# A change to a kernel

A Trainium2 kernel in Tile. Each change is traced through the code before it is run; then its result is given, and at the end why.

## The inputs

From the reference program:

~~~python
D_MODEL = 1024
BATCH = 1
SEQ = 1024
DEPTH = 1
D_MIX = D_MODEL
SC_WIDTH = D_MIX // 4
SC_GROUPS = 4
SC_KERNEL = 3
GDN_WIDTH = D_MIX // 2
GDN_HEADS = 4
GDN_HEAD_DIM = GDN_WIDTH // GDN_HEADS
GDN_CONV = 4
GDN_CHUNK = 64
SB_WIDTH = D_MIX - SC_WIDTH - GDN_WIDTH
SB_HEADS = 4
SB_HEAD_DIM = SB_WIDTH // SB_HEADS
SB_BLOCK = 128
D_FF = 256 * ((8 * D_MODEL // 3 + 255) // 256)
FFN_CONV = 3
NORM_EPS = 1e-6
SPLIT_SIZES = (SC_WIDTH, SC_WIDTH, SC_WIDTH,
               GDN_WIDTH, GDN_WIDTH, GDN_WIDTH, GDN_WIDTH, GDN_HEADS, GDN_HEADS,
               SB_WIDTH, SB_WIDTH, SB_WIDTH)
D_IN_PROJ = 3 * SC_WIDTH + 4 * GDN_WIDTH + 2 * GDN_HEADS + 3 * SB_WIDTH
kernel_name = 'hymba_style_conv_gdn_stickbreaking_hybrid'
_drawn_inputs = setup_inputs
def setup_inputs(seed: int = 0) -> dict:
    key = jax.random.key(seed)
    ks = jax.random.split(key, 16)
    f32 = jnp.float32
    nrm = lambda k, shape: jax.random.normal(k, shape, f32)
    dt = jnp.exp(jax.random.uniform(ks[6], (DEPTH, GDN_HEADS), f32, np.log(1e-3), np.log(1e-1)))
    return {
        'x': nrm(ks[0], (BATCH, SEQ, D_MODEL)),
        'w_norm_mix': 1.0 + 0.02 * nrm(ks[1], (DEPTH, D_MODEL)),
        'w_mix_in': nrm(ks[2], (DEPTH, D_MODEL, D_IN_PROJ)) * D_MODEL ** -0.5,
        'w_sconv': nrm(ks[3], (DEPTH, SC_KERNEL, SC_WIDTH)) * SC_KERNEL ** -0.5,
        'w_gdn_conv': nrm(ks[4], (DEPTH, GDN_CONV, 3 * GDN_WIDTH)) * GDN_CONV ** -0.5,
        'gdn_a_log': jnp.log(jax.random.uniform(ks[5], (DEPTH, GDN_HEADS), f32, 1.0, 16.0)),
        'gdn_dt_bias': dt + jnp.log(-jnp.expm1(-dt)),
        'w_gdn_norm': 1.0 + 0.02 * nrm(ks[7], (DEPTH, GDN_HEAD_DIM)),
        'w_mix_out': nrm(ks[8], (DEPTH, D_MIX, D_MODEL)) * D_MIX ** -0.5,
        'w_norm_ffn': 1.0 + 0.02 * nrm(ks[9], (DEPTH, D_MODEL)),
        'w_ffn_up': nrm(ks[10], (DEPTH, D_MODEL, 2 * D_FF)) * D_MODEL ** -0.5,
        'w_ffn_conv': nrm(ks[11], (DEPTH, FFN_CONV, 2 * D_FF)) * FFN_CONV ** -0.5,
        'w_ffn_down': nrm(ks[12], (DEPTH, D_FF, D_MODEL)) * D_FF ** -0.5,
        'w_norm_final': 1.0 + 0.02 * nrm(ks[13], (D_MODEL,)),
    }
def setup_inputs(seed=0):
    import zlib
    import numpy as np
    out = dict(_drawn_inputs(seed))
    spreads = {}
    factors = {'w_gdn_norm': 7.349, 'w_norm_ffn': 4.347, 'w_norm_final': 2.742}
    for name, (base, spread) in spreads.items():
        noise = np.random.default_rng([zlib.crc32(name.encode()), seed]).standard_normal(out[name].shape)
        drawn = base * np.exp(spread * noise) if base else spread * noise
        out[name] = __import__('jax').numpy.asarray(drawn.astype(out[name].dtype))
    for name, factor in factors.items():
        out[name] = (out[name] * factor).astype(out[name].dtype)
    return out
~~~

## The kernel

This version passes the check below. Parts that the changes do not touch are left out, as marked.

~~~python
from contextlib import ExitStack
import concourse.bass as bass
import concourse.tile as tile
from concourse import mybir
from concourse._compat import with_exitstack
from concourse.masks import make_identity
F32 = mybir.dt.float32
F32R = mybir.dt.float32r
AF = mybir.ActivationFunctionType
ALU = mybir.AluOpType
PSUM = bass.MemoryType.PSUM
DRAM = bass.MemoryType.DRAM
P = 128
L = 1024
D = 1024
KT = D // P
NB = L // P
GH = 4
SH = 4
FF = 2816
NF = FF // P
NU = NF // 2
PO = [h * NU + i for i in range(NU) for h in range(2)]
EPS = 1e-6
NEG = -1e30
_OFF = dict(scb=0, scc=256, sch=512, gq=768, gk=1280, gv=1792, gz=2304, gab=2816, sq=2824, sk=3080, sv=3336)
CM = [("sq", 0), ("sk", 0), ("gk", 0), ("gk", 1), ("gk", 2), ("gk", 3), ("gq", 0), ("sq", 1), ("sk", 1),
      ("gq", 1), ("gq", 2), ("gq", 3), ("gv", 0), ("gz", 0), ("gv", 1), ("gv", 2),
      ("gz", 1), ("gv", 3), ("gz", 2), ("gz", 3),
      ("scc", 0), ("sch", 0), ("scc", 1), ("sch", 1), ("scb", 0), ("scb", 1)]
C_WN = 0
C_WG = C_WN + KT
C_SC = C_WG + 1
C_GC = C_SC + 2 * 3
C_FC = C_GC + 12 * 4
C_AL = C_FC + 44 * 3
C_DT = C_AL + 4
C_N = C_DT + 4
X_AT = (1, 3, 4, 5)
R_SB0 = (1.323, 7)
R_GATE = (0.111, 8)
R_SB1 = (1.008, 70)
R_DEC = (0.471, 71)
R_P1 = (0.291, 80)
R_INV = (0.532, 110)
R_REST = (1.728, 155)
R_MO = 1.98
LB = 3
AHEAD = 8
DN_AHEAD = 6
DN_TAIL = 4
DN_HP = 100
HP = 10
@with_exitstack
def trunk(ctx: ExitStack, tc: tile.TileContext, xT, x, cst, wcm, wsv, wout, wnf, wup, wdn, wfin, out):
    nc = tc.nc
    sb = ctx.enter_context(tc.tile_pool(name="sb", bufs=1))
    dr = ctx.enter_context(tc.tile_pool(name="dr", bufs=1, space=DRAM))
    BUFS = dict(x8=8, e8=8, at=2, cv=4, s2=9, wr=2, wh=2, wl=2)
    def T(shape, dt, tag, name, bufs=None):
        return sb.tile(shape, dt, tag=tag, name=name, bufs=bufs or BUFS.get(tag, 1))
    def x8(shape, name, dt=F32):
        return T(shape, dt, "x8", name)
    def e8(shape, name, dt=F32):
        return T(shape, dt, "e8", name)
    def cv(name, dt=F32, tag="cv"):
        return T([P, 1024], dt, tag, name)
    def s2(name, dt=F32, shape=(P, 520)):
        return T(list(shape), dt, "s2", name)
    def small(shape, name, bufs=1):
        return T(shape, F32, name, name, bufs=bufs)
    def f32(ap):
        return ap.bitcast(F32)
    def copy(out_, in_, scale=None):
        if scale is None:
            nc.scalar.activation(out_, in_, AF.Copy)
        else:
            nc.scalar.activation(out_, in_, AF.Copy, scale=scale)
    def tt(eng, out_, a, b, op):
        eng.tensor_tensor(out_, a, b, op=op)
    def stt(out_, a, s, b, op0, op1):
        nc.vector.scalar_tensor_tensor(out_, a, s, b, op0=op0, op1=op1)
    mul, add, sub = ALU.mult, ALU.add, ALU.subtract
    ck = small([P, C_N], "ck")
    nc.scalar.dma_start(ck, cst)
    ident = small([P, P], "ident")
    make_identity(nc, ident)
# ... lines 88 to 97 left out
    kscr = dr.tile([GH, P, L], F32, name="kscr")
    qscr = dr.tile([GH, P, L], F32, name="qscr")
    vscr = dr.tile([GH, P, L], F32, name="vscr")
    zscr = dr.tile([GH, P, L], F32, name="zscr")
    gscr = dr.tile([NB * GH, P], F32, name="gscr")
    yscr = dr.tile([KT, P, L], F32, name="yscr")
    x2scr = dr.tile([NB, P, D], F32, name="x2scr")
    gst = dr.tile([NU, P, 7, 512], F32, name="gst")
    pp = ctx.enter_context(tc.tile_pool(name="psa", bufs=1, space=PSUM))
    ctx.enter_context(tc.manual_schedule(engines={mybir.EngineType.PE}))
    def mm(name):
        return pp.tile([P, 1024], F32, tag="mm", name=name, bufs=2)
    def ms(name):
        return pp.tile([P, 512], F32, tag="ms", name=name, bufs=4)
    def split_w(raw, shape, name, tags):
        h = T(shape, F32R, tags[0], name + "h")
        l = T(shape, F32R, tags[1], name + "l")
        copy(h, raw)
        tt(nc.gpsimd, l, raw, f32(h), sub)
        return h, l
    def load_w(src, shape, name, tags=("wh", "wl")):
        raw = T(shape, F32, "wr", name)
        nc.sync.dma_start(raw, src)
        return split_w(raw, shape, name, tags)
    xh, xl = [], []
    for i in range(KT // 2):
        xh.append(x8([P, 2, L], f"xh{i}", F32R))
        xl.append(x8([P, 2, L], f"xl{i}", F32R))
    def load_xT(k, parts=1):
        raw = cv(f"xT{k}")
        wn = ck[:, C_WN + k:C_WN + k + 1]
        w = L // parts
        for i in range(parts):
            t = slice(i * w, (i + 1) * w)
            nc.sync.dma_start(raw[:, t], xT[k * P:(k + 1) * P, t])
            h, l = xh[k // 2][:, k % 2, t], xl[k // 2][:, k % 2, t]
            copy(h, raw[:, t], scale=wn)
            stt(l, raw[:, t], wn, f32(h), mul, sub)
    def mm_cm(ps, w_h, w_l, k, first, last):
        for th in range(2):
            nc.tensor.matmul(ps[th], lhsT=w_h, rhs=xh[k // 2][:, k % 2, th * 512:(th + 1) * 512], start=first, stop=False)
        for th in range(2):
            nc.tensor.matmul(ps[th], lhsT=w_h, rhs=xl[k // 2][:, k % 2, th * 512:(th + 1) * 512], start=False, stop=False)
        for th in range(2):
            nc.tensor.matmul(ps[th], lhsT=w_l, rhs=xh[k // 2][:, k % 2, th * 512:(th + 1) * 512], start=False, stop=last)
    ssq = small([P, NB], "ssq")
    def load_x(i):
        xt = e8([P, 2, D], f"xs{i}")
        nc.sync.dma_start(xt, x[2 * i * P:(2 * i + 2) * P, :].rearrange("(a p) d -> p a d", p=P))
        return xt
    def square(i, xt):
        for a in range(2):
            nc.scalar.activation(xt[:, a, :], xt[:, a, :], AF.Square, accum_out=ssq[:, 2 * i + a:2 * i + a + 1])
    rstd = small([P, NB], "rstd")
    rb = T([P, L], F32, "rb", "rb")
    def stats():
        nc.scalar.activation(rstd, ssq, AF.Sqrt, bias=eps, scale=1.0 / D)
        nc.vector.reciprocal(rstd, rstd)
        diag = cv("diag")
        for i in range(NB):
            nc.vector.tensor_scalar(diag[:, i * P:(i + 1) * P], ident, rstd[:, i:i + 1], None, op0=mul)
        for th in range(2):
            pr = ms(f"prb{th}")
            nc.tensor.matmul(pr, lhsT=ones, rhs=diag[:, th * 512:(th + 1) * 512], start=True, stop=True)
            copy(rb[:, th * 512:(th + 1) * 512], pr)
# ... lines 163 to 181 left out
    def scaled(ps, name):
        p = cv(name)
        if len(ps) == 1:
            tt(nc.vector, p, ps[0], rb, mul)
        else:
            for th in range(2):
                s = slice(th * 512, (th + 1) * 512)
                tt(nc.vector, p[:, s], ps[th], rb[:, s], mul)
        return p
    def conv(p, name, w, taps):
        acc = cv(name)
        copy(acc, p, scale=w[:, taps - 1:taps])
        for s in range(1, taps):
            stt(acc[:, s:], p[:, :L - s], w[:, taps - 1 - s:taps - s], acc[:, s:], mul, add)
        return acc
    def silu_to(p, sg, dst):
        nc.scalar.activation(sg, p, AF.Sigmoid)
        tt(nc.gpsimd, p, p, sg, mul)
        nc.sync.dma_start(dst, p)
    qa, kk_, ql = {}, {}, e8([P, 2, L], "ql", F32R)
    scp = {}
    def halves(r):
        return slice(64 * r, 64 * r + 64), slice(64 - 64 * r, 128 - 64 * r)
    def epilogue(kind, j, ps):
        n = f"{kind}{j}"
        if kind == "scb":
            a = scp["conv", j]
            tt(nc.vector, a, ps[0], a, mul)
            nc.sync.dma_start(yscr[j], a)
            return
        finish(kind, j, scaled(ps, "p_" + n))
# ... lines 213 to 235 left out
        elif kind in ("scc", "sch"):
# ... lines 237 to 244 left out
    def get_w(idx):
        if idx not in wts:
            kind, j = CM[idx]
            wts[idx] = load_w(wcm[idx], [P, 1024], f"w{kind}{j}")
        return wts[idx]
    def dense(first, last):
        for idx in range(first, last):
            kind, j = CM[idx]
# ... lines 253 to 265 left out
        ws = [load_w(wsv[:, 4 * c:4 * c + 4, :], [P, 4, 264], f"wsv{c}") for c in range(2)]
# ... lines 267 to 277 left out
    def sv_mm(pv, w, k0, i):
        t = slice(i * P, (i + 1) * P)
        for k in range(k0, k0 + 4):
            w_h, w_l = w[0][:, k % 4, :], w[1][:, k % 4, :]
            h, l = xh[k // 2][:, k % 2, t], xl[k // 2][:, k % 2, t]
            nc.tensor.matmul(pv[:, 0:264], lhsT=h, rhs=w_h, start=k == 0, stop=False)
            nc.tensor.matmul(pv[:, 0:264], lhsT=h, rhs=w_l, start=False, stop=False)
            nc.tensor.matmul(pv[:, 0:264], lhsT=l, rhs=w_h, start=False, stop=k == KT - 1)
    def sv_out(pv, i):
        r = rstd[:, i:i + 1]
        dst = vst[i // 4][:, i % 4, :].rearrange("p (h two d) -> p h two d", h=SH, two=2)
        src = pv[:, 0:256].rearrange("p (h d) -> p h d", h=SH)
        copy(dst[:, :, 0, :], src, scale=r)
        stt(dst[:, :, 1, :], src, r, f32(dst[:, :, 0, :]), mul, sub)
        copy(gab[:, i, :], pv[:, 256:264], scale=r)
    PIECES = []
# ... lines 294 to 334 left out
        at = T([P, 4, 2, P], F32R, "at", "at" + nm)
# ... lines 336 to 344 left out
        at = sbs[i][0]
# ... lines 346 to 364 left out
        first, last = j * per, (j + 1) * per
# ... lines 366 to 418 left out
    def load_blk(dst, scr, n):
        nc.sync.dma_start(dst, scr[:, :, n * P:(n + 1) * P].rearrange("h p c -> p h c"))
    def v4(t):
        return t[:, 0:512].rearrange("p (h c) -> p h c", h=GH)
    def load_gf(dst, n, m):
        nc.sync.dma_start(dst, gscr[n * GH:(n + m) * GH, :].rearrange("(o h) c -> o (h c)", o=1).broadcast_to([P, m * GH * P]))
    def decay(g, n):
        for h in range(GH):
            stt(g[:, h, :], g[:, h, :], Gc[:, n, h:h + 1], maskadd, sub, ALU.min)
    def bc(ap, m=P):
        return ap.unsqueeze(2).broadcast_to([P, GH, m])
    def decays():
        for n in range(0, NB, 4):
            ut = e8([P, 4, GH, P], f"U{n}")
            U.append(ut)
            load_gf(ut.rearrange("p m h c -> p (m h c)"), n, 4)
            yield
            for m in range(4):
                decay(ut[:, m], n + m)
                yield
            nc.scalar.activation(ut, ut, AF.Exp)
            yield
    def prep1():
        kbs = {}
        def load_k(n):
            kbs[n] = v4(s2(f"kb{n}"))
            load_blk(kbs[n], kscr, n)
# ... lines 446 to 472 left out
    def inverse():
# ... lines 474 to 476 left out
        X = Xf.rearrange("p (i j) -> p i j", i=32)
# ... lines 478 to 494 left out
    QB = [(slice(64 * p, 64 * p + 32), slice(64 * p + 32, 64 * p + 64)) for p in range(2)]
# ... lines 496 to 519 left out
        py = ms(f"py{n}")
# ... lines 521 to 548 left out
        m2 = e8([P, 4, GH, P], f"m2{n}")
        at, dec, eg, kd = (m2[:, i] for i in range(4))
# ... lines 551 to 586 left out
    S = {}
# ... lines 588 to 599 left out
        p2 = ms(f"p2{n}")
# ... lines 601 to 622 left out
                nc.tensor.matmul(o, lhsT=s["at"][:, h, :], rhs=vn[:, h, :], start=False, stop=h == GH - 1)
            else:
                nc.tensor.matmul(o, lhsT=s["at"][:, h, :], rhs=vn[:, h, :], start=True, stop=True)
# ... lines 626 to 630 left out
        nc.scalar.activation(f, f, AF.Exp, scale=-0.5)
        on = s["on"] = v4(s2(f"on{n}"))
        tt(nc.vector, on, v4(po), bc(f), mul)
        yield
    def post(n):
        s = st[n]
        pt = ms(f"pyt{n}")
        for h in range(GH):
            nc.tensor.transpose(out=pt[:, h * P:(h + 1) * P], in_=s["on"][:, h, :], identity=ident)
        y = v4(s2(f"yg{n}"))
        stt(y, v4(pt), ck[:, C_WG:C_WG + 1], s["zb"], mul, mul)
        done.add(("post", n))
        nc.sync.dma_start(yscr[2:6, :, n * P:(n + 1) * P].rearrange("h p c -> p h c"), y)
    def adv(gen, steps=1):
        for _ in range(steps):
            with tc.high_priority(offset=HP):
                if next(gen, "end") == "end":
                    return False
        return True
    def weave(main, *others):
        credit = [0.0] * len(others)
        for step, _ in enumerate(main):
            for i, (g, rate, first) in enumerate(others):
                credit[i] += rate if step >= first else 0
                while credit[i] >= 1:
                    credit[i] -= 1
                    adv(g)
    def chained(*gens):
        for g in gens:
            yield from g
    def after(ready, gen):
        while not ready():
            yield
        yield from gen
    def mark(what):
        done.add(what)
        yield
    def set_log_exp():
        tc.keep_in_program_order(nc.scalar.preload_act_table_set("natural_log_exp_and_others"))
    def gdn_rest():
        while 19 not in done:
# ... lines 672 to 674 left out
        nc.scalar.activation(snk, snk, AF.Exp, scale=0.5)
# ... lines 676 to 699 left out
    def load_wo(k):
        t = x8([P, 2, D], f"wo{k}", F32R)
        h, l = t[:, 0, :], t[:, 1, :]
        raw = T([P, D], F32, "wr", f"wor{k}")
        nc.sync.dma_start(raw, wout[k * P:(k + 1) * P, :])
        copy(h, raw)
        tt(nc.gpsimd if k % 2 else nc.vector, l, raw, f32(h), sub)
        wo[k] = (h, l)
    def last_pair():
        idx = (len(CM) - 2, len(CM) - 1)
        pts = [mm(f"pd{i}") for i in idx]
        for k in range(KT):
            for i, pt in zip(idx, pts):
                w_h, w_l = get_w(i)
                mm_cm([pt[:, 0:512], pt[:, 512:1024]], w_h[:, k * P:(k + 1) * P], w_l[:, k * P:(k + 1) * P], k, k == 0, k == KT - 1)
                yield
            if k % 2 == 1 and k < KT - 1:
                load_wo(k - 1)
                load_wo(k)
# ... lines 719 to 721 left out
        load_wo(KT - 1)
    early = [(CM[t], scaled([g1[t]] if t < 2 else g1ps[2], f"p_{CM[t][0]}{CM[t][1]}")) for t in range(3)]
    def finish_early():
        for (kind, j), p in early:
            finish(kind, j, p)
            yield
    sb0, sb1 = sb_attention(0), sb_attention(1)
    rest = after(lambda: "t0" in done, gdn_rest())
    weave(chained(sv_gab(), dense(3, len(CM) - 2), last_pair()),
          (finish_early(), 0.5, 1),
          (sb0, *R_SB0),
          (gdn_gates(), *R_GATE),
          (sb1, *R_SB1),
          (decays(), *R_DEC),
          (chained(prep1(), mark("p1")), *R_P1),
          (after(lambda: "p1" in done, chained(inverse(), prep2(0), mark("t0"))), *R_INV),
          (rest, *R_REST))
    wnb = T([P, D], F32, "rb", "wnb")
    nc.sync.dma_start(wnb, wnf.broadcast_to([P, D]))
    mo = {}
    def mo_load(n):
        while ("post", n) not in done:
            assert adv(rest)
        yr = cv(f"yr{n}").rearrange("p (k t) -> p k t", k=KT)
        yl = yr.bitcast(F32R)
        xr = cv(f"xr{n}")
        yh = [s2(f"yh{n}{a}", F32R)[:, 0:512].rearrange("p (k t) -> p k t", k=4) for a in range(2)]
        for lo, hi in ((2, 8), (0, 2)) if n == 0 else ((0, 8),):
            nc.sync.dma_start(yr[:, lo:hi, :], yscr[lo:hi, :, n * P:(n + 1) * P].rearrange("k p t -> p k t"))
            for a in range(2):
                b, e = max(lo, 4 * a), min(hi, 4 * a + 4)
                if b < e:
                    h = yh[a][:, b - 4 * a:e - 4 * a, :]
                    copy(h, yr[:, b:e, :])
                    tt(nc.vector, yl[:, b:e, :], yr[:, b:e, :], f32(h), sub)
        nc.sync.dma_start(xr, x[n * P:(n + 1) * P, :])
        mo[n] = (xr, yh, yl, mm(f"pmo{n}"))
    def mo_mm(n, ks):
        xr, yh, yl, po = mo[n]
        for k in ks:
            h, l = yh[k // 4][:, k % 4, :], yl[:, k, :]
            wh_, wl_ = wo[k]
            first, last = k == (2 if n == 0 else 0), k == (1 if n == 0 else KT - 1)
            for c in range(2):
                nc.tensor.matmul(po[:, c * 512:(c + 1) * 512], lhsT=h, rhs=wh_[:, c * 512:(c + 1) * 512], start=first, stop=False)
            for c in range(2):
                nc.tensor.matmul(po[:, c * 512:(c + 1) * 512], lhsT=h, rhs=wl_[:, c * 512:(c + 1) * 512], start=False, stop=False)
# ... lines 769 to 771 left out
    HALF = D // 2
    FAC = {}
    H2_TAG = ("wr", "wr", "wh", "wh", "wl", "wl", "at", "at")
    def mo_ep(n):
        xr, _, _, po = mo[n]
        tt(nc.vector, xr, xr, po, add)
        h2 = cv(f"h2{n}", tag=H2_TAG[n])
        q2 = small([P, 1], "q2", bufs=2)
        nc.scalar.activation(h2, xr, AF.Square, accum_out=q2)
        nc.scalar.activation(q2, q2, AF.Sqrt, bias=eps, scale=1.0 / D)
        nc.vector.reciprocal(q2, q2)
        stt(h2, xr, q2, wnb, mul, mul)
        nc.sync.dma_start(x2scr[n], xr)
        mo[n] = h2
    def factor(what, n, src, tile_of):
        if what not in FAC:
            FAC[what] = [tile_of([P, 4, HALF], f"f{what}{a}", F32R) for a in "hl"]
        ph = ms(f"ph{what}{n}")
        for k in range(4):
            nc.tensor.transpose(out=ph[:, k * P:(k + 1) * P], in_=src[:, k * P:(k + 1) * P], identity=ident)
        t = slice(n * P, (n + 1) * P)
        dh, dl = (f[:, :, t] for f in FAC[what])
        phv = ph.rearrange("p (k t) -> p k t", k=4)
        copy(dh, phv)
        tt(nc.vector, dl, phv, f32(dh), sub)
    LO, HI = slice(0, HALF), slice(HALF, D)
    def mo_tr(n):
        h2 = mo[n]
        if n < NB // 2:
            factor("B11", n, h2[:, LO], e8)
            factor("B21", n, h2[:, HI], e8)
            return
        m = n - NB // 2
        h1 = mo[m]
        tt(nc.gpsimd, h1[:, LO], h2[:, LO], h1[:, LO], sub)
        factor("T1", m, h1[:, LO], e8)
        factor("B22", m, h2[:, HI], e8)
        tt(nc.gpsimd, h2[:, LO], h2[:, HI], h2[:, LO], sub)
        tt(nc.gpsimd, h2[:, HI], h2[:, HI], h1[:, LO], sub)
        tt(nc.gpsimd, h1[:, HI], h1[:, HI], h2[:, HI], sub)
    def mo_late(what, last=None):
        for m in range(NB // 2 - 1) if last is None else (last,):
            h1, h2 = mo[m], mo[m + NB // 2]
            factor(what, m, {"T2": h2[:, HI], "T3": h2[:, LO], "T4": h1[:, HI]}[what], x8)
    raws, ops, acc_of = {}, {}, {}
    OP_TAGS = ("s2",) * 4 + ("wh", "wl", "wr") * 2
    n_ops = [0]
    def op_tile(name):
        tag = OP_TAGS[n_ops[0] % len(OP_TAGS)]
        n_ops[0] += 1
        if tag == "s2":
            return [s2(name + a, F32R)[:, 0:HALF] for a in "hl"]
        t = T([P, 2, HALF], F32R, tag, name)
        return [t[:, 0, :], t[:, 1, :]]
    up_tiles = {}
    def up_load(i):
        if i < NF and i not in raws:
            if i == 0:
                raws[i] = [cv(f"wu{i}{a}") for a in range(2)]
            else:
                if not up_tiles:
                    up_tiles["raw"] = x8([P, 2, D], "wu")
                    up_tiles["sum"] = x8([P, 4, HALF], "ws")
                raws[i] = [up_tiles["raw"][:, a, :] for a in range(2)]
            for a in range(2):
                nc.sync.dma_start(raws[i][a], wup[2 * i + a])
    sums = {}
    def up_sum(i, what):
        if i == 0:
            if not sums:
                t = T([P, 2, HALF], F32, "rb", "ws0")
                sums.update({(0, "S1"): t[:, 0, :], (0, "S2"): t[:, 1, :], (0, "S4"): t[:, 0, :], (0, "S3"): t[:, 1, :]})
            return sums[0, what]
        return up_tiles["sum"][:, ("S1", "S2", "S4", "S3").index(what), :]
    def up_op(i, what):
        up_load(i)
        g, v = raws[i]
        a11, a12, a21, a22 = g[:, LO], g[:, HI], v[:, LO], v[:, HI]
        h, l = op_tile(f"{what}_{i}")
        src = {"A11": a11, "A12": a12, "A22": a22}.get(what)
        if src is None:
            src = up_sum(i, what)
            if what == "S1":
                tt(nc.gpsimd, src, a21, a22, add)
            elif what == "S2":
                tt(nc.vector, src, up_sum(i, "S1"), a11, sub)
            elif what == "S4":
                tt(nc.vector, src, a12, up_sum(i, "S2"), sub)
            else:
                tt(nc.gpsimd, src, a11, a21, sub)
        copy(h, src)
        tt(nc.vector if what != "A22" else nc.gpsimd, l, src, f32(h), sub)
        ops[i, what] = h, l
    def product(o, i, what, fac, first):
        h, l = ops.pop((i, what))
        bh, bl = FAC[fac]
        for k in range(4):
            wk = slice(k * P, (k + 1) * P)
            for j, (w, b) in enumerate(((h, bh), (h, bl), (l, bh))):
                nc.tensor.matmul(o, lhsT=w[:, wk], rhs=b[:, k, :], start=first and k + j == 0, stop=k == 3 and j == 2,
                                 skip_group_check=not first)
    G = [None]
    def left(u, g, v):
        a11, a21, a12, a22 = g[:, LO], g[:, HI], v[:, LO], v[:, HI]
        s1 = s2(f"ls{u}")[:, 0:HALF]
        nc.sync.dma_start(gst[u, :, 0, :], a11)
        nc.sync.dma_start(gst[u, :, 1:3, :], v.rearrange("p (a t) -> p a t", a=2))
        tt(nc.gpsimd, s1, a21, a22, add)
        tt(nc.gpsimd, a21, a11, a21, sub)
        tt(nc.gpsimd, a11, s1, a11, sub)
        tt(nc.gpsimd, a12, a12, a11, sub)
        nc.sync.dma_start(gst[u, :, 6, :], s1)
        nc.sync.dma_start(gst[u, :, 3:5, :], g.rearrange("p (a t) -> p a t", a=2))
        nc.sync.dma_start(gst[u, :, 5, :], a12)
    class Pair:
        def __init__(self, i):
            self.i = i
            self.x = mm(f"pu{i}")[:, 0:HALF]
            self.u, self.v = (cv(f"u{a}{i}", tag="at" if i % 2 else "cv") for a in "gv")
        def p1(self):
            product(self.x, self.i, "A11", "B11", True)
            copy(self.u[:, LO], self.x)
        def p2(self):
            y = ms(f"py{self.i}")
            product(y, self.i, "A12", "B21", True)
            tt(nc.vector, self.u[:, LO], y, self.u[:, LO], add)
        def p5(self):
            self.z = ms(f"pz{self.i}")
            product(self.z, self.i, "S1", "T1", True)
            copy(self.v[:, HI], self.z)
        def p6(self):
            product(self.x, self.i, "S2", "T2", False)
            copy(self.u[:, HI], self.x)
        def p3(self):
            product(self.z, self.i, "S4", "B22", False)
            tt(nc.vector, self.u[:, HI], self.z, self.u[:, HI], add)
        def p7(self):
            product(self.x, self.i, "S3", "T3", False)
            tt(nc.vector, self.v[:, HI], self.x, self.v[:, HI], add)
        def p4(self):
            product(self.x, self.i, "A22", "T4", False)
            copy(self.v[:, LO], self.x)
        def conv(self, half):
            src = (self.u, self.v)[half]
            t = 2 * self.i + half
            acc = cv(f"ua{t}")
            w = ck[:, C_FC + t * 3:C_FC + t * 3 + 3]
            copy(acc, src, scale=w[:, 2:3])
            stt(acc[:, 1:], src[:, :L - 1], w[:, 1:2], acc[:, 1:], mul, add)
            stt(acc[:, 2:], src[:, :L - 2], w[:, 0:1], acc[:, 2:], mul, add)
            if half == 0:
                nc.scalar.activation(acc, acc, AF.Silu)
                self.g = acc
            else:
                if self.i % 2 == 0:
                    G[0] = T([P, L], F32, "rb", f"g{self.i}")
                    tt(nc.vector, G[0], self.g, acc, mul)
                else:
                    g = self.v if self.i < NF - 1 else e8([P, L], f"g{self.i}")
                    tt(nc.vector, g, self.g, acc, mul)
                    left(self.i // 2, G[0], g)
    def out_proj():
        mo_load(0)
        for n in range(NB):
            if n + 1 < NB:
                mo_load(n + 1)
            yield from mo_mm(n, (2, 3, 4, 5, 6, 7, 0, 1) if n == 0 else range(KT))
            mo_ep(n)
            if n > 0:
                mo_tr(n - 1)
    weave(out_proj(), (rest, R_MO, 0))
    SEQ = [(i, w) for i in range(NF) for w in (("A11", "A12", "S1", "S2", "S4", "S3") if i == 0 else ("A11", "S1", "S2", "A12", "S4", "S3")) + ("A22",)]
    used, made = [0], [0]
    def ahead(n=1, far=AHEAD):
        used[0] += n
        while made[0] < min(len(SEQ), used[0] + far):
            up_op(*SEQ[made[0]])
            made[0] += 1
    ahead(0, 4)
    prev = Pair(0)
    prev.p1()
    mo_late("T2")
    prev.p2()
    mo_tr(NB - 1)
    mo_late("T2", NB // 2 - 1)
    mo_late("T3")
    mo_late("T3", NB // 2 - 1)
    mo_late("T4")
    mo_late("T4", NB // 2 - 1)
    ahead(2)
    prev.p5()
    ahead()
    prev.p6()
    ahead()
    prev.p3()
    ahead()
    prev.p7()
    ahead()
    for i in range(1, NF):
        pr = Pair(i)
        pr.p1()
        ahead()
        pr.p5()
        ahead()
        prev.p4()
        ahead()
        prev.conv(0)
        pr.p6()
        ahead()
        prev.conv(1)
        pr.p2()
        ahead()
        pr.p3()
        ahead()
        pr.p7()
        ahead()
        prev = pr
    wfb = T([P, D], F32, "rb", "wfb")
    nc.sync.dma_start(wfb, wfin.broadcast_to([P, D]))
    q3 = small([P, 2, NB], "q3")
    NT = NB // 2
    ORDER = ("P1", "P5", "P6", "P3", "P7", "P2", "P4")
    LEFT = dict(P1=0, P2=1, P4=2, P6=3, P7=4, P3=5, P5=6)
    RIGHT = dict(P1=(0, None, 0), P5=(1, (0, 1, 0), 0), P6=(3, (0, 3, 0), 0), P3=(None, None, 3), P7=(None, (1, 3, 1), 1),
                 P2=(2, None, 2), P4=(None, (2, 2, 0), 2))
    wq = [(x8 if u < 2 or u > 5 else e8)([P, 4, 512], f"wd{u}") for u in range(NU)]
    xq = {}
    DN_TAGS = (("wh", "wl"), ("wr", "wh"), ("wl", "wr"), ("cv", "cv"), ("cv", "cv"), None, ("at", "at"))
    dn_ops = {}
    def dn_tiles(name):
        tags = DN_TAGS[dn_made[0] % len(DN_TAGS)]
        if tags is None:
            t = T([P, 4, 512], F32R, "x8", name)
            return [t[:, 2 * i:2 * i + 2, :] for i in range(2)]
        return [T([P, 2, 512], F32R, tag, name + tag) for tag in tags]
    def dn_split(t, src):
        copy(t[:, 0, :], src)
        tt(nc.vector, t[:, 1, :], src, f32(t[:, 0, :]), sub)
        return t[:, 0, :], t[:, 1, :]
    def dn_quarter(u, q):
        r = u + (q // 2) * NU
        nc.sync.dma_start(wq[u][:, q, :], wdn[r * P:(r + 1) * P, (q % 2) * 512:(q % 2) * 512 + 512])
    def dn_op(what, u):
        q, made_, use = RIGHT[what]
        if q is not None:
            dn_quarter(u, q)
        raw = s2(f"ga{what}{u}")[:, 0:512]
        nc.sync.dma_start(raw, gst[u, :, LEFT[what], :])
        if made_:
            o, a, b = made_
            tt(nc.vector, wq[u][:, o, :], wq[u][:, a, :], wq[u][:, b, :], sub)
        tb, ta = dn_tiles(f"{what}{u}")
        dn_ops[what, u] = dn_split(tb, wq[u][:, use, :]) + dn_split(ta, raw)
    DSEQ = [(w, u) for w in ORDER for u in range(NU)]
    dn_made = [0]
    def dn_ahead(n):
        while dn_made[0] < min(len(DSEQ), n):
            dn_op(*DSEQ[dn_made[0]])
            dn_made[0] += 1
    def dn_mm(o, what, u, t, first):
        bh, bl, ah, al = dn_ops[what, u]
        tk = slice(t * P, (t + 1) * P)
        for j, (a, b) in enumerate(((ah, bh), (ah, bl), (al, bh))):
            nc.tensor.matmul(o, lhsT=a[:, tk], rhs=b, start=first and u == 0 and j == 0, stop=u == NU - 1 and j == 2,
                             skip_group_check=not first)
    def dn_x2(a, c):
        xq[a, c] = e8([P, NT, 512], f"x3{a}{c}")
        nc.sync.dma_start(xq[a, c], x2scr[NT * a:NT * a + NT, :, c * 512:(c + 1) * 512].rearrange("t p d -> p t d"))
    def dn_add(o, dst, src, t):
        tt(nc.vector, xq[dst][:, t, :], o[t], xq[src][:, t, :], add)
    def dn_sq(a, c, t):
        jk = s2(f"y{a}{c}_{t}")[:, 0:512]
        nc.scalar.activation(jk, xq[a, c][:, t, :], AF.Square, accum_out=q3[:, c, NT * a + t:NT * a + t + 1])
    def dn_first(a, c, t):
        dn_sq(a, c, t)
        tt(nc.gpsimd, xq[a, c][:, t, :], xq[a, c][:, t, :], wfb[:, c * 512:(c + 1) * 512], mul)
    def dn_last(a, c, t):
        dn_sq(a, c, t)
        n = NT * a + t
        r = small([P, 1], "r3", bufs=4)
        tt(nc.vector, r, q3[:, 0, n:n + 1], q3[:, 1, n:n + 1], add)
        nc.scalar.activation(r, r, AF.Sqrt, bias=eps, scale=1.0 / D)
        nc.vector.reciprocal(r, r)
        e, d = xq[a, 1 - c][:, t, :], xq[a, c][:, t, :]
        copy(e, e, scale=r)
        stt(d, d, r, wfb[:, c * 512:(c + 1) * 512], mul, mul)
        nc.sync.dma_start(out[n * P:(n + 1) * P, (1 - c) * 512:(2 - c) * 512], e)
        nc.sync.dma_start(out[n * P:(n + 1) * P, c * 512:(c + 1) * 512], d)
    def evacuate(what, o, t):
        if what == "P1":
            dn_add(o, (0, 0), (0, 0), t)
        elif what == "P5":
            dn_add(o, (1, 1), (1, 1), t)
        elif what == "P6":
            dn_add(o, (0, 1), (0, 1), t)
        elif what == "P3":
            dn_add(o, (0, 1), (0, 1), t)
            dn_first(0, 1, t)
        elif what == "P7":
            dn_add(o, (1, 1), (1, 1), t)
            dn_first(1, 1, t)
        elif what == "P2":
            dn_add(o, (0, 0), (0, 0), t)
            dn_last(0, 0, t)
        else:
            dn_add(o, (1, 0), (1, 0), t)
            dn_last(1, 0, t)
    dn_ahead(4)
    X = [ms(f"pdx{t}") for t in range(NT)]
    for c in ((0, 0), (1, 1), (0, 1)):
        dn_x2(*c)
    Z, late = None, []
    for i, what in enumerate(ORDER):
        if what in ("P5", "P2"):
            big = [mm(f"pdz{what}{a}") for a in range(2)]
            Z = [big[t // 2][:, (t % 2) * 512:(t % 2) * 512 + 512] for t in range(NT)]
        o = X if what in ("P1", "P6", "P7", "P4") else Z
        first = what in ("P1", "P5", "P2")
        tail = DN_TAIL if what == "P4" else 0
        for u in range(NU - tail):
            for t in range(NT):
                dn_mm(o[t], what, u, t, first)
            if i == 0 and u == 0:
                with tc.high_priority(offset=DN_HP):
                    prev.p4()
                    prev.conv(0)
                    prev.conv(1)
                dn_x2(1, 0)
            if late:
                evacuate(*late.pop(0))
            dn_ahead(i * NU + u + 1 + DN_AHEAD)
        if tail == 0:
            late = [(what, o, t) for t in range(NT)]
        for t in range(NT if tail else 0):
            for u in range(NU - tail, NU):
                dn_mm(o[t], what, u, t, first)
            evacuate(what, o, t)
def kernel(x, w_norm_mix, w_mix_in, w_sconv, w_gdn_conv, gdn_a_log, gdn_dt_bias, w_gdn_norm,
# ... lines 1110 to 1117 left out
    def pack(w, cols):
        return con(np.stack([w[:, c:c + P].reshape(KT, P, P).transpose(1, 0, 2).reshape(P, KT * P) for c in cols]))
    sv = np.concatenate([wi[:, _OFF["sv"]:_OFF["sv"] + 256], wi[:, _OFF["gab"]:_OFF["gab"] + 8]], axis=1)
    rep = lambda a: np.repeat(f(a)[0][None, :], P, axis=0)
    up_cols = [c for i in PO for c in (i * P, FF + i * P)]
    fc = f(w_ffn_conv)[0]
    cst = np.concatenate([
        f(w_norm_mix)[0].reshape(KT, P).T,
        f(w_gdn_norm)[0][:, None],
        f(w_sconv)[0].reshape(3, 2, P).transpose(2, 1, 0).reshape(P, 6),
        f(w_gdn_conv)[0].reshape(4, 12, P).transpose(2, 1, 0).reshape(P, 48),
        np.stack([fc[:, c:c + P].T for c in up_cols], axis=1).reshape(P, 44 * 3),
        rep(gdn_a_log), rep(gdn_dt_bias)], axis=1)
    arrays = dict(
        xT=con(xm.T), x=xm, cst=con(cst),
        wcm=pack(wi, [_OFF[k] + j * P for k, j in CM]),
        wsv=con(sv.reshape(KT, P, 264).transpose(1, 0, 2)),
        wout=con(f(w_mix_out)[0]), wnf=con(f(w_norm_ffn)), wup=pack(f(w_ffn_up)[0], up_cols),
        wdn=con(f(w_ffn_down)[0]), wfin=con(f(w_norm_final)[None, :]))
    nc = bacc.Bacc("TRN2", target_bir_lowering=False, num_devices=1)
    aps = {n: nc.dram_tensor(n + "_in", a.shape, F32, kind="ExternalInput").ap() for n, a in arrays.items()}
    out = nc.dram_tensor("out_dram", (L, D), F32, kind="ExternalOutput").ap()
    with tile.TileContext(nc) as tc:
        trunk(tc, *(aps[n] for n in ("xT", "x", "cst", "wcm", "wsv", "wout", "wnf", "wup", "wdn", "wfin")), out)
    r = run_bass_kernel_spmd(nc, [{n + "_in": a for n, a in arrays.items()}], core_ids=[0])
    return r.results[0]["out_dram"].reshape(1, L, D)
~~~

## The check

Each version is built for the chip and then run in the instruction-level simulator with its race detector on. The run must end, and the outputs must be finite and agree with the reference within bounds. A version can fail by a data race, a semaphore race, a deadlock, NaN or inf, wrong values, a read of memory that it has not written, or a refusal by the build. The simulator fills memory that was never written with NaN and refuses most reads of bytes that still belong to an earlier tile. Tile gives a tile its slot at its first write; tiles of one tag take their slots in the order in which the code first writes them, while other ready work may be reordered; a deadlock over slots is found when the kernel is built.

## Change 1, to the kernel above

~~~diff
--- before.py
+++ after.py
@@ -46,10 +46,8 @@
 R_REST = (1.728, 155)
 R_MO = 1.98
 LB = 3
-AHEAD = 8
 DN_AHEAD = 6
 DN_TAIL = 4
-DN_HP = 100
 HP = 10
 @with_exitstack
 def trunk(ctx: ExitStack, tc: tile.TileContext, xT, x, cst, wcm, wsv, wout, wnf, wup, wdn, wfin, out):
@@ -813,7 +811,7 @@
         for m in range(NB // 2 - 1) if last is None else (last,):
             h1, h2 = mo[m], mo[m + NB // 2]
             factor(what, m, {"T2": h2[:, HI], "T3": h2[:, LO], "T4": h1[:, HI]}[what], x8)
-    raws, ops, acc_of = {}, {}, {}
+    raws, ops = {}, {}
     OP_TAGS = ("s2",) * 4 + ("wh", "wl", "wr") * 2
     n_ops = [0]
     def op_tile(name):
@@ -824,41 +822,46 @@
         t = T([P, 2, HALF], F32R, tag, name)
         return [t[:, 0, :], t[:, 1, :]]
     up_tiles = {}
-    def up_load(i):
-        if i < NF and i not in raws:
-            if i == 0:
-                raws[i] = [cv(f"wu{i}{a}") for a in range(2)]
-            else:
-                if not up_tiles:
-                    up_tiles["raw"] = x8([P, 2, D], "wu")
-                    up_tiles["sum"] = x8([P, 4, HALF], "ws")
-                raws[i] = [up_tiles["raw"][:, a, :] for a in range(2)]
-            for a in range(2):
-                nc.sync.dma_start(raws[i][a], wup[2 * i + a])
+    def up_load(i, half=None):
+        if i >= NF:
+            return
+        if i == 0:
+            raws[i] = [cv(f"wu{i}{a}") for a in range(2)]
+        else:
+            if not up_tiles:
+                up_tiles["raw"] = x8([P, 2, D], "wu")
+                up_tiles["sum"] = x8([P, 4, HALF], "ws")
+            raws[i] = [up_tiles["raw"][:, a, :] for a in range(2)]
+        for a in range(2) if half is None else (half,):
+            nc.sync.dma_start(raws[i][a], wup[2 * i + a])
     sums = {}
-    def up_sum(i, what):
+    def up_place(i, what):
         if i == 0:
             if not sums:
                 t = T([P, 2, HALF], F32, "rb", "ws0")
                 sums.update({(0, "S1"): t[:, 0, :], (0, "S2"): t[:, 1, :], (0, "S4"): t[:, 0, :], (0, "S3"): t[:, 1, :]})
             return sums[0, what]
         return up_tiles["sum"][:, ("S1", "S2", "S4", "S3").index(what), :]
-    def up_op(i, what):
-        up_load(i)
+    def quarters(i):
         g, v = raws[i]
-        a11, a12, a21, a22 = g[:, LO], g[:, HI], v[:, LO], v[:, HI]
+        return g[:, LO], g[:, HI], v[:, LO], v[:, HI]
+    def up_sum(i, what):
+        a11, a12, a21, a22 = quarters(i)
+        o = up_place(i, what)
+        if what == "S1":
+            tt(nc.gpsimd, o, a21, a22, add)
+        elif what == "S2":
+            tt(nc.vector, o, up_place(i, "S1"), a11, sub)
+        elif what == "S4":
+            tt(nc.vector, o, a12, up_place(i, "S2"), sub)
+        else:
+            tt(nc.gpsimd, o, a11, a21, sub)
+    def up_split(i, what):
         h, l = op_tile(f"{what}_{i}")
+        a11, a12, a21, a22 = quarters(i)
         src = {"A11": a11, "A12": a12, "A22": a22}.get(what)
         if src is None:
-            src = up_sum(i, what)
-            if what == "S1":
-                tt(nc.gpsimd, src, a21, a22, add)
-            elif what == "S2":
-                tt(nc.vector, src, up_sum(i, "S1"), a11, sub)
-            elif what == "S4":
-                tt(nc.vector, src, a12, up_sum(i, "S2"), sub)
-            else:
-                tt(nc.gpsimd, src, a11, a21, sub)
+            src = up_place(i, what)
         copy(h, src)
         tt(nc.vector if what != "A22" else nc.gpsimd, l, src, f32(h), sub)
         ops[i, what] = h, l
@@ -870,12 +873,12 @@
             for j, (w, b) in enumerate(((h, bh), (h, bl), (l, bh))):
                 nc.tensor.matmul(o, lhsT=w[:, wk], rhs=b[:, k, :], start=first and k + j == 0, stop=k == 3 and j == 2,
                                  skip_group_check=not first)
-    G = [None]
-    def left(u, g, v):
+    def left_raw(u, g, v):
+        nc.sync.dma_start(gst[u, :, 0, :], g[:, LO])
+        nc.sync.dma_start(gst[u, :, 1:3, :], v.rearrange("p (a t) -> p a t", a=2))
+    def left_sums(u, g, v):
         a11, a21, a12, a22 = g[:, LO], g[:, HI], v[:, LO], v[:, HI]
         s1 = s2(f"ls{u}")[:, 0:HALF]
-        nc.sync.dma_start(gst[u, :, 0, :], a11)
-        nc.sync.dma_start(gst[u, :, 1:3, :], v.rearrange("p (a t) -> p a t", a=2))
         tt(nc.gpsimd, s1, a21, a22, add)
         tt(nc.gpsimd, a21, a11, a21, sub)
         tt(nc.gpsimd, a11, s1, a11, sub)
@@ -884,52 +887,70 @@
         nc.sync.dma_start(gst[u, :, 3:5, :], g.rearrange("p (a t) -> p a t", a=2))
         nc.sync.dma_start(gst[u, :, 5, :], a12)
     class Pair:
+        first = None
         def __init__(self, i):
             self.i = i
             self.x = mm(f"pu{i}")[:, 0:HALF]
-            self.u, self.v = (cv(f"u{a}{i}", tag="at" if i % 2 else "cv") for a in "gv")
-        def p1(self):
+        def place(self):
+            self.u, self.v = (cv(f"u{a}{self.i}", tag="at" if self.i % 2 else "cv") for a in "gv")
+        def m1(self):
             product(self.x, self.i, "A11", "B11", True)
+        def e1(self):
             copy(self.u[:, LO], self.x)
-        def p2(self):
-            y = ms(f"py{self.i}")
-            product(y, self.i, "A12", "B21", True)
-            tt(nc.vector, self.u[:, LO], y, self.u[:, LO], add)
-        def p5(self):
+        def m2(self):
+            self.y = ms(f"py{self.i}")
+            product(self.y, self.i, "A12", "B21", True)
+        def e2(self):
+            tt(nc.vector, self.u[:, LO], self.y, self.u[:, LO], add)
+        def m5(self):
             self.z = ms(f"pz{self.i}")
             product(self.z, self.i, "S1", "T1", True)
+        def e5(self):
             copy(self.v[:, HI], self.z)
-        def p6(self):
+        def m6(self):
             product(self.x, self.i, "S2", "T2", False)
+        def e6(self):
             copy(self.u[:, HI], self.x)
-        def p3(self):
+        def m3(self):
             product(self.z, self.i, "S4", "B22", False)
+        def e3(self):
             tt(nc.vector, self.u[:, HI], self.z, self.u[:, HI], add)
-        def p7(self):
+        def m7(self):
             product(self.x, self.i, "S3", "T3", False)
+        def e7(self):
             tt(nc.vector, self.v[:, HI], self.x, self.v[:, HI], add)
-        def p4(self):
+        def m4(self):
             product(self.x, self.i, "A22", "T4", False)
+        def e4(self):
             copy(self.v[:, LO], self.x)
-        def conv(self, half):
+        def taps(self, half):
+            t = C_FC + (2 * self.i + half) * 3
+            return ck[:, t:t + 1], ck[:, t + 1:t + 2], ck[:, t + 2:t + 3]
+        def ca(self, half):
+            self.acc = cv(f"ua{2 * self.i + half}")
+            copy(self.acc, (self.u, self.v)[half], scale=self.taps(half)[2])
+        def cb(self, half):
             src = (self.u, self.v)[half]
-            t = 2 * self.i + half
-            acc = cv(f"ua{t}")
-            w = ck[:, C_FC + t * 3:C_FC + t * 3 + 3]
-            copy(acc, src, scale=w[:, 2:3])
-            stt(acc[:, 1:], src[:, :L - 1], w[:, 1:2], acc[:, 1:], mul, add)
-            stt(acc[:, 2:], src[:, :L - 2], w[:, 0:1], acc[:, 2:], mul, add)
-            if half == 0:
-                nc.scalar.activation(acc, acc, AF.Silu)
-                self.g = acc
+            stt(self.acc[:, 1:], src[:, :L - 1], self.taps(half)[1], self.acc[:, 1:], mul, add)
+        def cc(self, half):
+            src = (self.u, self.v)[half]
+            stt(self.acc[:, 2:], src[:, :L - 2], self.taps(half)[0], self.acc[:, 2:], mul, add)
+        def cs(self):
+            nc.scalar.activation(self.acc, self.acc, AF.Silu)
+            self.g = self.acc
+        def cg(self):
+            if self.i % 2 == 0:
+                o = Pair.first = T([P, L], F32, "rb", f"g{self.i}")
             else:
-                if self.i % 2 == 0:
-                    G[0] = T([P, L], F32, "rb", f"g{self.i}")
-                    tt(nc.vector, G[0], self.g, acc, mul)
-                else:
-                    g = self.v if self.i < NF - 1 else e8([P, L], f"g{self.i}")
-                    tt(nc.vector, g, self.g, acc, mul)
-                    left(self.i // 2, G[0], g)
+                o = self.v if self.i < NF - 1 else e8([P, L], f"g{self.i}")
+                self.args = self.i // 2, Pair.first, o
+            tt(nc.vector, o, self.g, self.acc, mul)
+        def raw(self):
+            if self.i % 2:
+                left_raw(*self.args)
+        def sums(self):
+            if self.i % 2:
+                left_sums(*self.args)
     def out_proj():
         mo_load(0)
         for n in range(NB):
@@ -940,64 +961,15 @@
             if n > 0:
                 mo_tr(n - 1)
     weave(out_proj(), (rest, R_MO, 0))
-    SEQ = [(i, w) for i in range(NF) for w in (("A11", "A12", "S1", "S2", "S4", "S3") if i == 0 else ("A11", "S1", "S2", "A12", "S4", "S3")) + ("A22",)]
-    used, made = [0], [0]
-    def ahead(n=1, far=AHEAD):
-        used[0] += n
-        while made[0] < min(len(SEQ), used[0] + far):
-            up_op(*SEQ[made[0]])
-            made[0] += 1
-    ahead(0, 4)
-    prev = Pair(0)
-    prev.p1()
-    mo_late("T2")
-    prev.p2()
-    mo_tr(NB - 1)
-    mo_late("T2", NB // 2 - 1)
-    mo_late("T3")
-    mo_late("T3", NB // 2 - 1)
-    mo_late("T4")
-    mo_late("T4", NB // 2 - 1)
-    ahead(2)
-    prev.p5()
-    ahead()
-    prev.p6()
-    ahead()
-    prev.p3()
-    ahead()
-    prev.p7()
-    ahead()
-    for i in range(1, NF):
-        pr = Pair(i)
-        pr.p1()
-        ahead()
-        pr.p5()
-        ahead()
-        prev.p4()
-        ahead()
-        prev.conv(0)
-        pr.p6()
-        ahead()
-        prev.conv(1)
-        pr.p2()
-        ahead()
-        pr.p3()
-        ahead()
-        pr.p7()
-        ahead()
-        prev = pr
-    wfb = T([P, D], F32, "rb", "wfb")
-    nc.sync.dma_start(wfb, wfin.broadcast_to([P, D]))
     q3 = small([P, 2, NB], "q3")
     NT = NB // 2
     ORDER = ("P1", "P5", "P6", "P3", "P7", "P2", "P4")
     LEFT = dict(P1=0, P2=1, P4=2, P6=3, P7=4, P3=5, P5=6)
     RIGHT = dict(P1=(0, None, 0), P5=(1, (0, 1, 0), 0), P6=(3, (0, 3, 0), 0), P3=(None, None, 3), P7=(None, (1, 3, 1), 1),
                  P2=(2, None, 2), P4=(None, (2, 2, 0), 2))
-    wq = [(x8 if u < 2 or u > 5 else e8)([P, 4, 512], f"wd{u}") for u in range(NU)]
-    xq = {}
-    DN_TAGS = (("wh", "wl"), ("wr", "wh"), ("wl", "wr"), ("cv", "cv"), ("cv", "cv"), None, ("at", "at"))
-    dn_ops = {}
+    wq, xq = [], {}
+    DN_TAGS = (("wh", "wl"), ("wr", "wh"), ("wl", "wr"), ("cv", "cv"), None, ("cv", "cv"), ("at", "at"))
+    dn_ops, dn_raw = {}, {}
     def dn_tiles(name):
         tags = DN_TAGS[dn_made[0] % len(DN_TAGS)]
         if tags is None:
@@ -1013,27 +985,31 @@
         nc.sync.dma_start(wq[u][:, q, :], wdn[r * P:(r + 1) * P, (q % 2) * 512:(q % 2) * 512 + 512])
     def dn_op(what, u):
         q, made_, use = RIGHT[what]
-        if q is not None:
+        if q is not None and (q > 0 or u > 5):
             dn_quarter(u, q)
-        raw = s2(f"ga{what}{u}")[:, 0:512]
-        nc.sync.dma_start(raw, gst[u, :, LEFT[what], :])
+        if (what, u) not in dn_raw:
+            dn_load(what, u)
+        raw = dn_raw.pop((what, u))
         if made_:
             o, a, b = made_
             tt(nc.vector, wq[u][:, o, :], wq[u][:, a, :], wq[u][:, b, :], sub)
         tb, ta = dn_tiles(f"{what}{u}")
+        dn_made[0] += 1
         dn_ops[what, u] = dn_split(tb, wq[u][:, use, :]) + dn_split(ta, raw)
     DSEQ = [(w, u) for w in ORDER for u in range(NU)]
     dn_made = [0]
     def dn_ahead(n):
         while dn_made[0] < min(len(DSEQ), n):
             dn_op(*DSEQ[dn_made[0]])
-            dn_made[0] += 1
     def dn_mm(o, what, u, t, first):
         bh, bl, ah, al = dn_ops[what, u]
         tk = slice(t * P, (t + 1) * P)
         for j, (a, b) in enumerate(((ah, bh), (ah, bl), (al, bh))):
             nc.tensor.matmul(o, lhsT=a[:, tk], rhs=b, start=first and u == 0 and j == 0, stop=u == NU - 1 and j == 2,
                              skip_group_check=not first)
+    def dn_part(u):
+        for t in range(NT):
+            dn_mm(X[t], "P1", u, t, True)
     def dn_x2(a, c):
         xq[a, c] = e8([P, NT, 512], f"x3{a}{c}")
         nc.sync.dma_start(xq[a, c], x2scr[NT * a:NT * a + NT, :, c * 512:(c + 1) * 512].rearrange("t p d -> p t d"))
@@ -1076,9 +1052,186 @@
         else:
             dn_add(o, (1, 0), (1, 0), t)
             dn_last(1, 0, t)
-    dn_ahead(4)
-    X = [ms(f"pdx{t}") for t in range(NT)]
-    for c in ((0, 0), (1, 1), (0, 1)):
+    X = []
+    def dn_load(what, u):
+        raw = s2(f"ga{what}{u}")[:, 0:512]
+        nc.sync.dma_start(raw, gst[u, :, LEFT[what], :])
+        dn_raw[what, u] = raw
+    up_load(0)
+    up_split(0, "A11")
+    up_split(0, "A12")
+    up_load(1)
+    up_split(1, "A11")
+    up_split(1, "A12")
+    up_sum(0, "S1")
+    up_sum(0, "S2")
+    p0 = Pair(0)
+    p0.place()
+    p0.m1()
+    p0.e1()
+    mo_late("T2")
+    p0.m2()
+    p0.e2()
+    mo_tr(NB - 1)
+    p1 = Pair(1)
+    p1.m1()
+    mo_late("T3")
+    mo_late("T2", NB // 2 - 1)
+    p1.m2()
+    mo_late("T4")
+    mo_late("T3", NB // 2 - 1)
+    mo_late("T4", NB // 2 - 1)
+    p1.place()
+    up_split(0, "S1")
+    up_split(0, "S2")
+    p0.m5()
+    p0.e5()
+    p1.e1()
+    p1.e2()
+    up_sum(0, "S4")
+    up_split(0, "S4")
+    up_sum(0, "S3")
+    up_split(0, "S3")
+    p0.m6()
+    p0.e6()
+    up_split(0, "A22")
+    up_sum(1, "S1")
+    up_sum(1, "S3")
+    up_split(1, "S1")
+    up_sum(1, "S2")
+    up_split(1, "S2")
+    p0.m3()
+    p0.e3()
+    up_sum(1, "S4")
+    up_split(1, "S4")
+    p0.m7()
+    p0.e7()
+    up_split(1, "A22")
+    up_split(1, "S3")
+    up_load(2)
+    p1.m5()
+    p1.e5()
+    p0.ca(0)
+    p0.cb(0)
+    p0.cc(0)
+    up_split(2, "A11")
+    up_sum(2, "S1")
+    up_sum(2, "S3")
+    p0.m4()
+    p0.e4()
+    p0.cs()
+    up_split(2, "S1")
+    up_sum(2, "S2")
+    up_split(2, "S2")
+    p1.m6()
+    p1.e6()
+    p0.ca(1)
+    p0.cb(1)
+    up_split(2, "A12")
+    up_sum(2, "S4")
+    p0.cc(1)
+    up_split(2, "S4")
+    p0.cg()
+    p1.m3()
+    p1.e3()
+    up_split(2, "A22")
+    up_split(2, "S3")
+    up_load(3)
+    p1.m7()
+    ordered = ExitStack()
+    E = mybir.EngineType
+    ordered.enter_context(tc.manual_schedule(engines={E.DVE, E.Activation, E.Pool, E.SP}))
+    prev = p1
+    for i in range(2, NF):
+        pr, n, more = Pair(i), i + 1, i + 1 < NF
+        pr.place()
+        pr.m1()
+        prev.e7()
+        prev.ca(0)
+        if more:
+            up_split(n, "A11")
+        else:
+            wq.extend((x8 if u < 2 or u > 5 else e8)([P, 4, 512], f"wd{u}") for u in range(NU))
+            for u in range(2):
+                dn_quarter(u, 0)
+            dn_load("P1", 0)
+        prev.cb(0)
+        pr.m5()
+        pr.e1()
+        if more:
+            up_sum(n, "S1")
+            up_sum(n, "S3")
+        prev.cc(0)
+        prev.m4()
+        prev.cs()
+        if more:
+            up_sum(n, "S2")
+            up_split(n, "A12")
+            up_split(n, "S2")
+        else:
+            for u in range(2, 6):
+                dn_quarter(u, 0)
+        pr.m6()
+        pr.e5()
+        prev.e4()
+        if more:
+            up_sum(n, "S4")
+            up_split(n, "S1")
+        else:
+            dn_op("P1", 0)
+        prev.ca(1)
+        pr.m2()
+        pr.e6()
+        up_load(n + 1, 0)
+        prev.cb(1)
+        if more:
+            up_split(n, "S4")
+        prev.cc(1)
+        pr.m3()
+        pr.e2()
+        if more:
+            up_split(n, "A22")
+        else:
+            for u in (1, 2):
+                dn_load("P1", u)
+        prev.cg()
+        prev.raw()
+        pr.m7()
+        pr.e3()
+        if more:
+            up_split(n, "S3")
+        up_load(n + 1, 1)
+        prev.sums()
+        prev = pr
+    X.extend(ms(f"pdx{t}") for t in range(NT))
+    dn_load("P1", 3)
+    dn_op("P1", 1)
+    dn_op("P1", 2)
+    dn_part(0)
+    prev.e7()
+    prev.ca(0)
+    prev.cb(0)
+    prev.m4()
+    prev.cc(0)
+    prev.cs()
+    dn_op("P1", 3)
+    dn_load("P1", 4)
+    dn_load("P1", 5)
+    dn_part(1)
+    prev.e4()
+    prev.ca(1)
+    dn_op("P1", 4)
+    prev.cb(1)
+    prev.cc(1)
+    dn_part(2)
+    prev.cg()
+    dn_op("P1", 5)
+    prev.raw()
+    ordered.close()
+    prev.sums()
+    wfb = T([P, D], F32, "rb", "wfb")
+    nc.sync.dma_start(wfb, wfin.broadcast_to([P, D]))
+    for c in ((0, 0), (1, 1), (0, 1), (1, 0)):
         dn_x2(*c)
     Z, late = None, []
     for i, what in enumerate(ORDER):
@@ -1088,15 +1241,9 @@
         o = X if what in ("P1", "P6", "P7", "P4") else Z
         first = what in ("P1", "P5", "P2")
         tail = DN_TAIL if what == "P4" else 0
-        for u in range(NU - tail):
+        for u in range(3 if i == 0 else 0, NU - tail):
             for t in range(NT):
                 dn_mm(o[t], what, u, t, first)
-            if i == 0 and u == 0:
-                with tc.high_priority(offset=DN_HP):
-                    prev.p4()
-                    prev.conv(0)
-                    prev.conv(1)
-                dn_x2(1, 0)
             if late:
                 evacuate(*late.pop(0))
             dn_ahead(i * NU + u + 1 + DN_AHEAD)
~~~

### Trace

1. Hunks in order.
- `AHEAD`, `DN_HP`, `acc_of` removed.
- `up_load(i, half)` can reload one half of `wu` (x8); `up_op` splits into `up_sum` and `up_split`.
- `left` splits into `left_raw` (gst 0..2) and `left_sums` (s2, gst 3..6).
- `Pair` splits into matmul steps `m*` (mm, ms), evacuations `e*`, conv steps (cv, rb, e8).
- `wq` is made at i=21; `DN_TAGS` swaps entries 4 and 5; `dn_op` skips quarter 0 for u≤5; `dn_load`, `dn_part` added.
- New prologue, a loop under `manual_schedule` for DVE, ACT, Pool and SP, new tail; `wfb` and all four `dn_x2` move after it.
- The P1 loop starts at u=3.

2. What can still fail? Tile derives semaphores from traced accesses, so data follows trace order. The risks are a wrong trace order and a slot cycle, since five engines now keep program order.

3. Does each sum precede its overwrite? For pair 0, S4 shares `t[:, 0, :]` with S1 and S3 shares `t[:, 1, :]` with S2. Trace: sum S1, sum S2, split S1, split S2, sum S4 (reads S2), split S4, sum S3. Each overwrite follows the last read. Pairs 1 and up have four separate places in `ws`.

4. Is `wu` reloaded too early? In trip i, g is read by split A11, sum S3, sum S2, split A12 and sum S4; `up_load(n + 1, 0)` follows all five. v is read by sums S1, S3 and split A22; `up_load(n + 1, 1)` follows them. In the prologue `up_load(2)` and `up_load(3)` follow `up_split(.., "A22")` and every sum. At i=20, n+1=22 returns at `i >= NF`.

5. Is a PSUM partial read before the next product adds to it? Bank x of a pair: m1, e1, m6, e6, m7, e7 (next trip), m4, e4. In trip i+1 `prev.e7()` precedes `prev.m4()`. z: m5, e5, m3, e3. `e2` adds onto u[LO] after `e1`; `e3` after `e6`; `e7` after `e5`. `ca(0)` needs e2 and e3, both in the earlier trip; `ca(1)` follows e4 and e7. The Trainium skill, PSUM — Partial Sum Buffer, says a first matmul clears the written-bits of its whole bank; x, y and z each own a bank, so no group clears another's. p1 runs m1, m2, e1, e2, m5, e5, m6, e6, m3, e3, m7, the same chains. `cs` stores `self.g` before `ca(1)` rebinds `acc`.

6. mm slots (2). pu0 and pu1 wait on pmo6 and pmo7, read in `mo_ep`, traced earlier. `pr.m1()` at trip i needs pu(i-2), last read by `prev.e4()` in trip i-1. ms: two tiles per trip, four slots. `pdx0..3` wait on pz21 and py21, read by e3 and e2 before the tail.

7. cv slots (4) in the prologue. wu00, wu01, ug0, uv0 fill it; yr and xr tiles are released by `mo_ep(7)`. ua0 needs a wu0 slot: their last reads (sum S3, split A22) precede `p0.ca(0)`. ua1 takes the other. ua2 (`prev.ca(0)`) and then ug2 (e1), both in trip 2, need slots of ug0, uv0, ua0 or ua1, released by `cc(0)`, `cc(1)` and `cg`.

8. cv in steady state. Trip 2: live ua2 (`prev.ca(0)`), ug2, uv2, ua3 = 4; `prev.cg()` frees ua2 and ua3. `left_sums` works on rb and at tiles. Trip 3: ug2, uv2, ua4, ua5 = 4; ug2 is also free after `cc(0)`. at (2): ug3 at e1 needs ug1, last read by `cc(0)` in trip 2. uv3 at e5 needs uv1, last read by the gst DMAs of `prev.sums()` at the end of trip 2, earlier in trace. In the prologue `p1.e1()` needs an at slot held by h2 of blocks 6 and 7; `mo_late` T2/T3 read them earlier in trace.

9. Operand tiles. The cycle of 10 is s2×4, wh, wl, wr, wh, wl, wr; each s2 operand takes two tiles of 9 slots. Operands 0-3 (A11, A12 of pairs 0 and 1) take 8 slots; `weave` does not visibly drain `rest`, and `gdn_rest` is left out. Operands 4-6 (S1_0 wh, S2_0 wl, S4_0 wr) need h2 slots: wh holds h2 and h3, wl h4 and h5, wr h0 and h1, all released by `mo_late` T3/T4, traced before `up_split(0, "S1")`. Operands 10-13 (S1_1, S2_1... S4_1, A22_1, S3_1 by count) follow m1, m2 of both pairs. Recount: 7 S3_0 wh, 8 A22_0 wl, 9 S1_1 wr, 10 S2_1, 11 S4_1, 12 A22_1, 13 S3_1 on s2, 14 A11_2 wh (S1_0 freed by m5), 15 S1_2 wl (S2_0 freed), 16 S2_2 wr (S4_0), 17 A12_2 wh (S3_0 at m7), 18 S4_2 wl (A22_0 at m4), 19 A22_2 wr (S1_1 at m5). All freed earlier in trace.

10. The window test. Operand k needs k-10's slot for s2, and k-6 or k-10... precisely the previous-but-one of its tag: with two slots and two uses per cycle that is k-10. Operand 20 (S3_2, s2) needs S2_1, freed by `p1.m6()`. Loop: 21 A11_3 needs 11 (S4_1, m3 done). 22 A12_3 needs 12 (A22_1): `prev.m4()` precedes it. 23 S2_3 needs 13 (S3_1, m7 done). 24 S1_3 needs 14 (m1). 25 S4_3 needs 15 (m5). 26 A22_3 needs 16 (m6). 27 S3_3 needs 17 (m2). Steady order A11, A12, S2, S1, S4, A22, S3; k-10 is three places back in the previous pair: A11_n needs S4(n-2), A12_n A22(n-2) (m4 just before), S2_n S3(n-2), S1_n A11(n-1), S4_n A12(n-1) (m2 before), A22_n S2(n-1), S3_n S1(n-1). All precede. `ls` takes the ninth s2 slot.

11. Trip 21 and tail. x8: T2, T3, T4 pairs hold 6, wu and ws 2; both are released in trip 20 (split S3_21 last), so wd0 and wd1 fit. e8: B11, B21, T1, B22 hold 8; quarters u=2..5 follow m1 and m5, which free B11 and T1: four slots. g21 on e8 follows m2 and m3. Pair 21 operands are 147..153: A11 wh, A12 wl, S2 wr, S1, S4, A22, S3 on s2. `dn_op("P1", 0)` takes wh and wl: the other slots, 144 and 145 (S4_20, A22_20), are freed by m3 and m4. s2: eight held; `dn_load` 0 takes the ninth after ls; loads 1, 2 follow m5 and m3; ls9 follows split of ga0 and m7. Ops 1, 2 use wr, wh, wl, wr: free. cv: ua42 plus op 3's two, then ua43 = 4; op 4 takes x8 after m7 frees T3; op 5's cv waits for `cg` (two freed), traced before it. Op 6 at: ug21 and uv21 freed by `cc`. wd6..10 take five x8 slots freed after m4: 2+5+1 = 8. rb: g20 is freed by `prev.sums()`, traced before `wfb`. e8: 4 wq, g21, 4 xq = 9; the fourth waits for g21, freed by sums, and is read only at P4.

12. Indices. gst[0..5] are written long before their loads; gst[10] before `dn_op("P1", 10)`. `dn_part(0)` carries `start`; u=3 uses op 3; `dn_ahead(10)` continues from 6. With tags of period 7, op k+7 needs op k consumed: at u=3 ops 7..9 need ops 0..2, done.

13. Forecast. No value or slot fault was found. The riskiest new access is the half reload of `wu`, closed by `up_sum(n, "S4")` preceding `up_load(n + 1, 0)`; a slot deadlock under the fixed order is the remaining risk. A pass is expected.

Verdict before the run: it passes the check (chance of passing: 72 in 100).

### Result

The version passed the check.

## Why change 1 passed

A near version deadlocked:

~~~text
DeadlockException: Deadlock detected!
Tile wd2_5516 (needed by I-8978, InstDMACopy from kernel.py::988) is waiting for a slot of tag 'e8' of pool 'sb' (bufs=8); all of that tag's slots are held by fB11h_4986, fB11l_4987, fB21h_4995, fB21l_4996, fB22h_5340, fB22l_5341, fT1h_5331, fT1l_5332.
Tile ws0_5549 (needed by I-5550, InstTensorTensor from kernel.py::78) is waiting for a slot of tag 'rb' of pool 'sb' (bufs=1); all of that tag's slots are held by wfb_5511.
[cut]
~~~

From that version to this one:

~~~diff
--- before.py
+++ after.py
@@ -962,6 +962,4 @@
                 mo_tr(n - 1)
     weave(out_proj(), (rest, R_MO, 0))
-    wfb = T([P, D], F32, "rb", "wfb")
-    nc.sync.dma_start(wfb, wfin.broadcast_to([P, D]))
     q3 = small([P, 2, NB], "q3")
     NT = NB // 2
@@ -970,6 +968,5 @@
     RIGHT = dict(P1=(0, None, 0), P5=(1, (0, 1, 0), 0), P6=(3, (0, 3, 0), 0), P3=(None, None, 3), P7=(None, (1, 3, 1), 1),
                  P2=(2, None, 2), P4=(None, (2, 2, 0), 2))
-    wq = [(x8 if u < 2 or u > 5 else e8)([P, 4, 512], f"wd{u}") for u in range(NU)]
-    xq = {}
+    wq, xq = [], {}
     DN_TAGS = (("wh", "wl"), ("wr", "wh"), ("wl", "wr"), ("cv", "cv"), None, ("cv", "cv"), ("at", "at"))
     dn_ops, dn_raw = {}, {}
@@ -1155,4 +1152,5 @@
             up_split(n, "A11")
         else:
+            wq.extend((x8 if u < 2 or u > 5 else e8)([P, 4, 512], f"wd{u}") for u in range(NU))
             for u in range(2):
                 dn_quarter(u, 0)
@@ -1232,4 +1230,6 @@
     ordered.close()
     prev.sums()
+    wfb = T([P, D], F32, "rb", "wfb")
+    nc.sync.dma_start(wfb, wfin.broadcast_to([P, D]))
     for c in ((0, 0), (1, 1), (0, 1), (1, 0)):
         dn_x2(*c)
~~~

The weakest place is tag `rb`, which has one slot (bufs=1 in the message). The deciding rule comes from the check's statement: a tile gets its slot at its first write, and tiles of one tag are first written in code order. Each `rb` tile must therefore be releasable without the next. The order in the printed code is `rb`, `wnb`, `ws0`, the even tiles `g0` to `g20`, `wfb`. It holds because `nc.sync.dma_start(wfb, wfin.broadcast_to([P, D]))` stands after the last `prev.sums()`, which holds the last reads of `g20`.

The near version loads `wfb` right after `weave(out_proj(), (rest, R_MO, 0))`, before `up_sum(0, "S1")` writes `ws0`. `wfb` is read only in `dn_first` and `dn_last`, which need the down projection, hence `gst`, hence pair 0's sums in `ws0`. The message names that cycle: `ws0_5549` waits for `rb`, held by `wfb_5511`. The wait of `wd2_5516` on `e8` is likely a consequence: B11, B21, T1 and B22 stay live until pair 21's products, which never come. The message is cut. The diff also moves the `tile()` calls of `wq`, but their first writes in `dn_quarter` stay in place, so by the rule above that move changes no slot order. In the passing version `pr.m1()` and `pr.m5()` free four `e8` slots before `dn_quarter(2, 0)`.

In the original kernel the same two lines stood after the pair loop, behind the first write of `g20`. The near version's deadlock arises at build time and gives no program. The passing version on a chip: not run.

The trace in hindsight. Step 11 decided it: "g20 is freed by `prev.sums()`, traced before `wfb`". It did not check the earlier `rb` links (`wnb`, `ws0`, `g0`), and step 13 ranked the `wu` reload above `rb`.

Step 11 has one false clause: "ls9 follows split of ga0 and m7". `ls9` belongs to pair 19 and is made at the end of trip 20, before `dn_load("P1", 0)`; trip 21 has `prev` = 20 and makes no `ls` tile; `ls10` follows `ordered.close()`.

Step 9 first lists S1_1 among operands 10-13; it is operand 9, on `wr`, as the recount in the same step gives. Step 9's `s2` count rested on the partly left-out `gdn_rest`. The pass settles that doubt and the slot deadlock left open in step 13, for the build and the simulator only.

To carry over. When a block of Tile code is moved earlier, list the first writes of every one-slot tag in their new code order. Check that no tile written early is last read by work that needs a later tile of the same tag.
